# A change to a kernel

A Trainium2 kernel in raw Bass. Each change is traced through the code before it is run; then its result is given, and at the end why.

## The inputs

From the reference program:

~~~python
D_MODEL = 2048
BATCH = 1
SEQ = 256
DEPTH = 1
DEC_BATCH = 8
DEC_SEQ = 1
PAST_LEN = 2048
PAGE_SIZE = 128
N_META = 16
GLA_HEADS = 4
GLA_DK = 128
GLA_DV = 256
GLA_RANK = 16
GLA_TAU = 16.0
GLA_CHUNK = 64
SWA_HEADS = 16
SWA_KV_HEADS = 4
SWA_GROUP = SWA_HEADS // SWA_KV_HEADS
SWA_HD = 64
WINDOW = 128
D_FF = 5632
EPS = 1e-6
GLA_QK = GLA_HEADS * GLA_DK
GLA_V = GLA_HEADS * GLA_DV
SWA_Q = SWA_HEADS * SWA_HD
SWA_KV = SWA_KV_HEADS * SWA_HD
SPLITS = (GLA_QK, GLA_QK, GLA_V, GLA_V, GLA_RANK, SWA_Q, SWA_KV, SWA_KV, D_MODEL, D_MODEL)
IN_PROJ = 2 * GLA_QK + 2 * GLA_V + GLA_RANK + SWA_Q + 2 * SWA_KV + 2 * D_MODEL
kernel_name = "hybrid_gla_swa_macaron_meta_step"
F32 = jnp.float32
_drawn_inputs = setup_inputs
def setup_inputs(seed: int = 0) -> dict:
    key = jax.random.key(seed)
    ks = jax.random.split(key, 32)
    WB = min(WINDOW, PAST_LEN)
    def nrm(k, shape, scale):
        return jax.random.normal(k, shape, F32) * scale
    def gain(k, shape):
        return 1.0 + 0.02 * jax.random.normal(k, shape, F32)
    return {
        "x_prompt": nrm(ks[0], (BATCH, SEQ, D_MODEL), 1.0),
        "x_sample": nrm(ks[1], (DEC_BATCH, DEC_SEQ, D_MODEL), 1.0),
        "cache_meta_k": nrm(ks[2], (DEPTH, DEC_BATCH, N_META, SWA_KV_HEADS, SWA_HD), 1.0),
        "cache_meta_v": nrm(ks[3], (DEPTH, DEC_BATCH, N_META, SWA_KV_HEADS, SWA_HD), 1.0),
        "cache_win_k": nrm(ks[4], (DEPTH, DEC_BATCH, WB, SWA_KV_HEADS, SWA_HD), 1.0),
        "cache_win_v": nrm(ks[5], (DEPTH, DEC_BATCH, WB, SWA_KV_HEADS, SWA_HD), 1.0),
        "state_gla": nrm(ks[6], (DEPTH, DEC_BATCH, GLA_HEADS, GLA_DK, GLA_DV), 1.0),
        "meta_tokens": nrm(ks[7], (N_META, D_MODEL), 1.0),
        "ffn1_norm": gain(ks[8], (DEPTH, D_MODEL)),
        "ffn1_w_in": nrm(ks[9], (DEPTH, D_MODEL, 2 * D_FF), D_MODEL ** -0.5),
        "ffn1_w_out": nrm(ks[10], (DEPTH, D_FF, D_MODEL), D_FF ** -0.5),
        "mix_norm": gain(ks[11], (DEPTH, D_MODEL)),
        "w_in": nrm(ks[12], (DEPTH, D_MODEL, IN_PROJ), D_MODEL ** -0.5),
        "gla_a_up": nrm(ks[13], (DEPTH, GLA_RANK, GLA_QK), GLA_RANK ** -0.5),
        "gla_a_bias": nrm(ks[14], (DEPTH, GLA_QK), 0.1),
        "gla_out_norm": gain(ks[15], (DEPTH, GLA_V)),
        "w_gla_o": nrm(ks[16], (DEPTH, GLA_V, D_MODEL), GLA_V ** -0.5),
        "swa_sinks": nrm(ks[17], (DEPTH, SWA_HEADS), 0.5),
        "w_swa_o": nrm(ks[18], (DEPTH, SWA_Q, D_MODEL), SWA_Q ** -0.5),
        "gate_bias": nrm(ks[19], (DEPTH, 2 * D_MODEL), 0.1),
        "w_out": nrm(ks[20], (DEPTH, D_MODEL, D_MODEL), D_MODEL ** -0.5),
        "ffn2_norm": gain(ks[21], (DEPTH, D_MODEL)),
        "ffn2_w_in": nrm(ks[22], (DEPTH, D_MODEL, 2 * D_FF), D_MODEL ** -0.5),
        "ffn2_w_out": nrm(ks[23], (DEPTH, D_FF, D_MODEL), D_FF ** -0.5),
        "final_norm": gain(ks[24], (D_MODEL,)),
    }
def setup_inputs(seed=0):
    import zlib
    import numpy as np
    out = dict(_drawn_inputs(seed))
    spreads = {}
    factors = {'ffn1_norm': 4.987,
     'gla_out_norm': 59.653,
     'swa_sinks': 64.0,
     'gate_bias': 4.288,
     'ffn2_norm': 21.479,
     'final_norm': 22.479,
     'cache_meta_k': 5.456,
     'cache_meta_v': 4.177,
     'w_swa_o': 3.311}
    for name, (base, spread) in spreads.items():
        noise = np.random.default_rng([zlib.crc32(name.encode()), seed]).standard_normal(out[name].shape)
        drawn = base * np.exp(spread * noise) if base else spread * noise
        out[name] = __import__('jax').numpy.asarray(drawn.astype(out[name].dtype))
    for name, factor in factors.items():
        out[name] = (out[name] * factor).astype(out[name].dtype)
    return out
~~~

## The kernel

This version passes the check below. Parts that the changes do not touch are left out, as marked.

~~~python
from contextlib import ExitStack
import numpy as np
import concourse.bass as bass
from concourse import mybir
ALU = mybir.AluOpType
ACT = mybir.ActivationFunctionType
AX = mybir.AxisListType
F32 = mybir.dt.float32
F32R = mybir.dt.float32r
P = 128
D = 2048
DFF = 5632
KD = D // P
# ... lines 14 to 16 left out
NP_, NS, NM = 256, 8, 16
TR = NP_ + NS
TA = TR + NM
M0 = TR
GH, DK, DV, RANK = 4, 128, 256, 16
TAU = 16.0
CK = 16
NCK = NP_ // CK
NH, HD, WIN = 16, 64, 128
# ... lines 26 to 30 left out
GLA_IN = SWA_IN + 6
GATE_A = GLA_IN + 8
GLA_R = GATE_A + 8
GATE_B = GLA_R + 4
# ... lines 35 to 39 left out
GQ, GK, GV, SQ, SK, SV, KDUP = 0, 4, 8, 16, 24, 26, 28
def build_layer(nc, t):
    ctx = ExitStack()
    with ctx:
# ... lines 44 to 58 left out
        proj = sb("proj", [P, 32, TA])
        rstd = sb("rstd", [P, TA])
        gadT = sb("gadT", [P, TA])
        y3_hi = y_hi[:].rearrange("p (k t) -> p k t", k=KD)
        y3_lo = y_lo[:].rearrange("p (k t) -> p k t", k=KD)
# ... lines 64 to 80 left out
        R = sb("scratch", [P, 6848])
# ... lines 82 to 115 left out
        S = at(3232, GH, DV)
        Pd = at(4256, CK, GH, CK)
        k_tok = at(5280, 512, parts=CK)
        gv_tok = at(5792, 1024, parts=CK)
        a_smp = at(6816, GH, NS)
        kd, edl, eb, qd = (hT[:, GH * i:GH * i + GH, M0:TA] for i in range(4))
        vbuf, dl, attT = proj[:, 16:24, M0:TA], proj[:, 24:28, M0:TA], proj[0:CK, 28:32, M0:TA]
        S0 = R[:, 3136:3136 + 3 * GH * DV].rearrange("p (n h v) -> p n h v", n=3, h=GH)
# ... lines 124 to 127 left out
        r_act, r_sg = a_up[:, 0:TR], gadT[:, 0:TR]
        siga = proj[:, 16:32, 0:TR]
        merged = proj[:, 0:16, 0:TR]
        bank = [ctx.enter_context(nc.psum_tensor(f"bank{i}", [P, 512], F32)) for i in range(8)]
        raw_loaded = [sem("raw_loaded0"), sem("raw_loaded1")]
        hi_split, lo_split = sem("hi_split"), sem("lo_split")
        slab_done, bank_free = sem("slab_done"), sem("bank_free")
# ... lines 135 to 163 left out
        rhi_done, rlo_done, r_sum = sem("rhi_done"), sem("rlo_done"), sem("r_sum")
        n_pick, n_vbc, n_decay, n_state, n_o, n_oT = (
            sem(n) for n in ("n_pick", "n_vbc", "n_decay", "n_state", "n_o", "n_oT"))
        r_sig, siga_done = sem("r_sig"), sem("siga_done")
        r_done = sem("r_done")
# ... lines 169 to 177 left out
        def chunk_cols(c):
            return slice(M0, TA) if c is None else (
                slice(c * CK, (c + 1) * CK) if isinstance(c, int) else bass.ds(c * CK, CK))
        def later(u, n=1):
            return not isinstance(u, int) or u > n
        def key_decay(act, u):
            act.wait_ge(g_dl, u + 1)
            act.activation(edl, dl, ACT.Exp, scale=1.0 / TAU).then_inc(g_edl, 1)
# ... lines 186 to 188 left out
        def start_decay(act, cols, u):
            if later(u, 0):
                act.wait_ge(g_S, 4 * u)
            if later(u):
                act.wait_ge(g_qd, u - 1)
            act.activation(eb, bc[:, :, cols], ACT.Exp, scale=1.0 / TAU).then_inc(g_eb, 1)
        def to_tokens(act, u):
            act.wait_ge(g_vt, u + 1)
            if later(u, 0):
                act.wait_ge(g_kv, u)
            if later(u):
                act.wait_ge(g_o, u - 1)
            act.activation(gv_tok[:, 0:512], bank[4][0:CK, :], ACT.Copy).then_inc(g_vtok, 1)
            act.activation(gv_tok[:, 512:], bank[5][0:CK, :], ACT.Copy).then_inc(g_vtok, 1)
            act.wait_ge(g_kt, u + 1)
            act.activation(k_tok, bank[3][0:CK, :], ACT.Copy).then_inc(g_ktok, 1)
        def out_tile(act, c):
            act.wait_ge(g_o, c + 1)
            act.activation(oT[:, :, chunk_cols(c)], bank[2][:, P:2 * P].rearrange("p (a b) -> p a b", a=8),
                           ACT.Copy).then_inc(g_oT, 1)
# ... lines 209 to 212 left out
        def decay_to_end(dve, c, u):
            if later(u, 0):
                dve.wait_ge(g_kd, u)
            dve.tensor_tensor(dl, bc[:, :, end_col(c)].broadcast_to([P, GH, CK]), bc[:, :, chunk_cols(c)],
                              ALU.subtract).then_inc(g_dl, 1)
        def decayed_keys(dve, c, u):
            if later(u, 0):
                dve.wait_ge(g_kt, u)
            dve.wait_ge(g_edl, u + 1)
            dve.tensor_tensor(kd, proj[:, GK:GK + 4, chunk_cols(c)], edl, ALU.mult).then_inc(g_kd, 1)
# ... lines 223 to 226 left out
        def pair_diffs(dve, c, u):
# ... lines 228 to 230 left out
            dve.tensor_tensor(Pd, by_t(b), by_s(b), ALU.subtract).then_inc(g_diff, 1)
            dve.wait_ge(g_diff, 2 * u - 1)
            dve.tensor_scalar(Pd, Pd, 0.0, None, ALU.min).then_inc(g_diff, 1)
        def pair_products(dve, c, u):
            cols = chunk_cols(c)
            dve.wait_ge(g_exp, u)
            dve.tensor_tensor(Pd, Pd, by_s(proj[:, GK:GK + 4, cols]), ALU.mult).then_inc(g_pk, 1)
            dve.wait_ge(g_pk, u)
            dve.tensor_tensor(Pd, Pd, by_t(proj[:, GQ:GQ + 4, cols]), ALU.mult).then_inc(g_P, 1)
        def attention(dve, u):
            dve.wait_ge(g_att, u)
            dve.tensor_tensor(attT, bank[2][0:CK, 0:GH * CK].rearrange("p (h t) -> p h t", h=GH), causal[:],
                              ALU.mult).then_inc(g_attT, 1)
        def new_state(dve, u):
            dve.wait_ge(g_kv, u + 1)
            if later(u, 0):
                dve.wait_ge(g_o, u)
                dve.wait_ge(g_S, 4 * u)
                dve.wait_ge(g_eb, u + 1)
            for h in range(GH):
                kv = bank[6 + h // 2][:, (h % 2) * DV:(h % 2 + 1) * DV]
                if later(u, 0):
                    dve.scalar_tensor_tensor(S[:, h], S[:, h], eb[:, h, CK - 1:CK], kv, ALU.mult, ALU.add).then_inc(g_S, 1)
                else:
                    dve.tensor_copy(S[:, h], kv).then_inc(g_S, 1)
        def turn(pe, u):
            pe.wait_ge(g_vbuf, u + 1)
            if later(u, 0):
                pe.wait_ge(g_vtok, 2 * u)
            for j in range(8):
                last = pe.transpose(bank[4 + j // 4][0:CK, (j % 4) * P:(j % 4 + 1) * P], vbuf[:, j], ident[:])
            last.then_inc(g_vt, 1)
            pe.wait_ge(g_kd, u + 1)
            if later(u, 0):
                pe.wait_ge(g_ktok, u)
            for h in range(GH):
                last = pe.transpose(bank[3][0:CK, h * DK:(h + 1) * DK], kd[:, h], ident[:])
            last.then_inc(g_kt, 1)
        def attend(pe, u):
            pe.wait_ge(g_P, u)
            if later(u):
                pe.wait_ge(g_oT, u - 1)
            for s in range(CK):
# ... lines 274 to 298 stand in the diff
        def _(sp):
            def load_slab(src, half, b, kt, first=False):
                if not first:
                    sp.wait_ge(lo_split, 2 * half + b - 1)
                sp.dma_start(raw[:, b, 0:kt * P], src).then_inc(raw_loaded[b], 16)
            def load_pairs(w, half0, pairs, kt, i0=0):
                with sp.Fori(i0, pairs) as i:
                    for b in range(2):
                        load_slab(w[bass.ds(i, 1), b], half0 + i, b, kt)
# ... lines 308 to 311 left out
            load_slab(t["w1_in"][0:1, 0], 0, 0, KD, first=True)
            for q in range(1, 4):
                load_tokens(q)
            load_slab(t["w1_in"][0:1, 1], 0, 1, KD, first=True)
# ... lines 316 to 322 left out
            def ffn(w_in, w_out, half0, first=False):
# ... lines 324 to 347 left out
        def _(pool):
# ... lines 349 to 354 left out
            def add_square(h, n_sq, T, tiles=1):
                pool.tensor_tensor(sq[:, 0:T], h, h, ALU.mult).then_inc(sq_done, 1)
# ... lines 357 to 364 left out
            def residual_squares(r, half0, T):
                pool.wait_ge(bank_free, 2 * half0)
                zero_acc(r)
                with pool.Fori(0, KD) as m:
                    pool.wait_ge(bank_free, 2 * half0 + m + 1)
                    pool.wait_ge(acc_done, KD * r + m)
                    add_square(hT[:, bass.ds(m, 1), 0:T], KD * r - KD // 2 + m + 1, T)
            residual_squares(1, SWA_IN - KD // 2, TA)
            pool.wait_ge(bank_free, 2 * GLA_IN)
            pool.dma_start(t["kvT"][:, :, 0:WIN], proj[:, SK:SK + 4, NP_ - WIN:NP_]).then_inc(kv_out, 16)
            pool.dma_start(t["kvT"][:, :, WIN:], proj[:, SK:SK + 4, M0:TA]).then_inc(kv_out, 16)
# ... lines 376 to 389 left out
            pool.wait_ge(vwin_loaded, 16 * (1 + NS))
            pool.dma_start(t["winv"], v_win).then_inc(win_out, 16)
            pool.wait_ge(win_out, 32)
            pool.wait_ge(swa_pe, 1)
            pool.dma_start(v_meta_s, t["v_meta"]).then_inc(vmeta_loaded, 16)
            pool.wait_ge(prep_dve, 9)
            pool.tensor_copy(vbuf, proj[:, GV:GV + 8, M0:TA]).then_inc(g_vbuf, 1)
            def store_state(u):
# ... lines 398 to 415 stand in the diff
            for u in range(NS):
                b = u % 3
                if u >= 3:
                    pool.wait_ge(s0_stored[b], 16 * (u // 3))
                pool.dma_start(S0[:, b], t["state_in"][u]).then_inc(s0_loaded[b], 16)
                if u >= 2:
                    store_state(u - 2)
            for u in range(NS - 2, NS):
                store_state(u)
            pool.wait_ge(on_std, GH)
            for j in range(8):
                if j >= 4:
                    pool.wait_ge(on_g, j - 3)
                pool.tensor_tensor(rsum[:, j % 4], y3_hi[:, j].bitcast(F32), y3_lo[:, j].bitcast(F32),
# ... lines 430 to 432 left out
                pool.tensor_tensor(ow[:, j % 4], ow[:, j % 4], rsum[:, j % 4], ALU.mult).then_inc(on_g, 1)
# ... lines 434 to 436 left out
        def _(act):
            def split_hi(half, b, kt, first=False):
                act.wait_ge(raw_loaded[b], 16 * (half + 1))
                if not first:
                    act.wait_ge(slab_done, 2 * half + b - 1)
                act.activation(w_hi[:, b, 0:kt * P], raw[:, b, 0:kt * P], ACT.Copy).then_inc(hi_split, 1)
# ... lines 443 to 450 left out
            def ffn(half0, f0, s_hi, T, r_next=None, x_next=None, kt_after=KD):
                for c in range(CH):
                    h0 = half0 + c * (FC + KD // 2)
                    def inner(i, kt_next):
                        half, f = h0 + i, f0 + c * FC + i
                        split_hi(half + 1, 0, kt_next)
                        act.wait_ge(bank_free, 2 * half + 1)
                        act.activation(sig[:, 0:T], a_n[:, 0:T], ACT.Sigmoid).then_inc(sig_done, 1)
                        split_hi(half + 1, 1, kt_next)
                        act.wait_ge(s_done, f + 1)
                        act.activation(s_hi[:, bass.ds(i, 1), 0:T], s32[:, 0:T], ACT.Copy).then_inc(shi_done, 1)
# ... lines 462 to 466 left out
                    def outer(i, kt_next, split=True):
                        for b in range(2):
                            if split:
                                split_hi(h1 + i + 1, b, kt_next)
                            if last and x_next is not None:
                                act.wait_ge(bank_free, 2 * (h1 + i) + b + 1)
# ... lines 473 to 520 left out
            for u in range(8):
                half = GLA_IN + u
                split_hi(half + 1, 0, KD)
                if u == 0:
                    act.wait_ge(vtr_done, 1)
                    act.activation(v_tok, bank[2][:].rearrange("p (a b) -> p a b", a=2), ACT.Copy).then_inc(vtok_done, 1)
                    act.activation(v_meta, bank[3][0:NM, 0:256], ACT.Copy).then_inc(vtok_done, 1)
                    act.activation(v_new, bank[4][0:NS, 0:256], ACT.Copy).then_inc(vtok_done, 1)
# ... lines 529 to 534 left out
            act.activation(k_new, proj[:, SK:SK + 2, NP_:TR], ACT.Copy).then_inc(knew_done, 1)
            act.wait_ge(qpad_done, 1)
            for gp in range(2):
                for jp in range(2):
# ... lines 539 to 542 left out
                    act.activation(dst, src, ACT.Copy).then_inc(qpad_done, 1)
            def gate_a(half, m):
                act.activation(siga[:, m], siga[:, m], ACT.Sigmoid, bias=gbias[:, 0, m]).then_inc(siga_done, 1)
            for e in range(8):
# ... lines 547 to 562 left out
                act.wait_ge(bank_free, 2 * half + b + 1)
                gate_a(half, slice(e, e + 1))
                if e == 2:
                    act.wait_ge(kwin_loaded, 32)
                    act.wait_ge(knew_done, 1)
                    act.activation(kT_win[:, :, :, WIN].rearrange("p b g -> p g b"), k_new, ACT.Copy).then_inc(knew_done, 1)
                if e == 3:
                    act.wait_ge(swa_pe, 1)
                    act.activation(sT, bank[2][:, 0:P], ACT.Copy).then_inc(swa_act, 1)
                    act.activation(sT_meta, bank[3][0:NM, 0:P], ACT.Copy).then_inc(swa_act, 1)
# ... lines 573 to 576 left out
                if e == 5:
                    act.wait_ge(prep_dve, 9)
                    act.activation(a_smp, bc[:, :, NP_:TR], ACT.Exp, scale=1.0 / TAU).then_inc(prep_act, 1)
                    key_decay(act, 0)
                    start_decay(act, slice(M0, TA), 0)
                if e == 6:
                    act.wait_ge(swa_pe, 3)
                    act.activation(pTs, bank[3][:, 0:P], ACT.Copy).then_inc(swa_act, 1)
                    act.activation(pTs_meta, bank[3][0:NM, P:2 * P], ACT.Copy).then_inc(swa_act, 1)
                    key_decay(act, 1)
            act.wait_ge(swa_pe, 4)
            for gp in range(2):
# ... lines 589 to 626 stand in the diff
                if u >= 2:
                    act.wait_ge(n_vbc, u - 1)
                act.activation(pick[:, u % 2], ones[0:32 + NS, :], ACT.Copy,
                               scale=pick_scale[0:32 + NS, u:u + 1]).then_inc(n_pick, 1)
            act.activation(v_split.rearrange("p (a b) -> p a b", a=8),
                           ones[0:32 + NS, :].unsqueeze(1).broadcast_to([32 + NS, 8, P]), ACT.Copy,
                           scale=0.0).then_inc(nv_zero, 1)
            act.wait_ge(nv_tr, 1)
            act.wait_ge(nv_zero, 1)
            for q in range(2):
                act.activation(v_split[0:NS, 512 * q:512 * q + 512], bank[4 + q][0:NS, :], ACT.Copy).then_inc(nv_hi, 1)
            pick_token(0)
            for u in range(NS):
                half, b = GATE_B + u // 2, u % 2
# ... lines 641 to 651 stand in the diff
            act.wait_ge(n_o, NS)
            act.activation(oT[:, :, NP_ + NS - 1], bank[3][:, 0:8], ACT.Copy).then_inc(n_oT, 1)
            act.wait_ge(n_oT, NS)
            act.wait_ge(g_oT, NCK)
            act.wait_ge(s0_stored[2], 16 * 2)
            for h in range(GH):
                act.activation(osq[h // 2][:, h % 2 * 2:h % 2 * 2 + 2], oT[:, 2 * h:2 * h + 2, :], ACT.Square).then_inc(on_sq, 1)
            for h in range(GH):
                half, b = GATE_B + 4 + h // 2, h % 2
                split_hi(half + 1, b, KD)
                if h == 0:
                    act.wait_ge(s0_stored[0], 16 * 3)
                    for g in range(GH):
                        act.wait_ge(on_sum, g + 1)
                        act.activation(ostd[:, g], bank[2 + g][:, 0:TR], ACT.Sqrt, bias=eps[:, 0:1],
                                       scale=1.0 / DV).then_inc(on_std, 1)
                if h:
                    for q in range(2 * h - 2, 2 * h):
                        act.wait_ge(on_g, q + 1)
                        act.activation(y3_hi[:, q], ow[:, q % 4], ACT.Copy).then_inc(ohi_done, 1)
                act.wait_ge(bank_free, 2 * half + b + 1)
                gate_b(4 + h)
            for q in range(2 * GH - 2, 2 * GH):
                act.wait_ge(on_g, q + 1)
                act.activation(y3_hi[:, q], ow[:, q % 4], ACT.Copy).then_inc(ohi_done, 1)
            with act.Fori(0, 6) as i:
                for b in range(2):
                    split_hi(MERGE1 + i + 1, b, KD)
            def merged_hi(q):
                act.wait_ge(merged_done, 4 * q if q else KD)
                act.activation(x_hi[:, 4 * q:4 * q + 4, 0:TR], merged[:, 4 * q:4 * q + 4, :], ACT.Copy).then_inc(mhi_done, 1)
            for i in range(4):
                half = MERGE2 + i
                split_hi(half + 1, 0, KD)
                act.wait_ge(bank_free, 2 * half + 1)
                act.activation(sigb, gb_n, ACT.Sigmoid, bias=gbias[:, 1, i:i + 1]).then_inc(sigb_done, 1)
# ... lines 688 to 692 left out
            def w_out(i):
                for b in range(2):
                    split_hi(W_OUT + i + 1, b, KD)
                    act.wait_ge(bank_free, 2 * (W_OUT + i) + b + 1)
# ... lines 697 to 703 left out
        def _(dve):
            def split_lo(half, b, kt):
                dve.wait_ge(hi_split, 2 * half + b + 1)
                dve.tensor_tensor(w_lo[:, b, 0:kt * P], raw[:, b, 0:kt * P], w_hi[:, b, 0:kt * P].bitcast(F32),
                                  ALU.subtract).then_inc(lo_split, 1)
            def tile_lo(r, m, x, T, n):
                dve.wait_ge(xhi_done, n)
                dve.scalar_tensor_tensor(x[1][:, m, 0:T], hT[:, m, 0:T], gains[:, r, m],
                                         x[0][:, m, 0:T].bitcast(F32), ALU.mult, ALU.subtract).then_inc(xlo_done, 1)
            def inverse(r, T):
                dve.wait_ge(std_done, r + 1)
                dve.reciprocal(rstd[:, 0:T], std[:, 0:T]).then_inc(rstd_done, 1)
# ... lines 716 to 809 left out
            def out_lo(u):
                g, q0 = u // 2, (u % 2) * WIN
                dve.wait_ge(sohi_done, 2 * u + 2)
                for jp in range(2):
                    src = bank[6][0:HD, :].rearrange("p (j e q) -> p e j q", j=2, e=2)[:, jp]
                    rows, tiles = slice(64 * jp, 64 * jp + 64), slice(8 + 2 * g, 10 + 2 * g)
                    dve.tensor_tensor(y3_lo[rows, tiles, q0:q0 + WIN], src,
                                      y3_hi[rows, tiles, q0:q0 + WIN].bitcast(F32), ALU.subtract).then_inc(solo_done, 1)
# ... lines 818 to 826 left out
            def gate_a(half, b, m):
                dve.wait_ge(slab_done, 2 * half + b + 1)
                dve.tensor_tensor(siga[:, m], bank[b][:, 0:TR], rstd[:, 0:TR], ALU.mult).then_inc(bank_free, 1)
                split_lo(half + 1, b, KD)
# ... lines 831 to 833 left out
            for e in range(8):
# ... lines 835 to 843 left out
                if e == 4:
# ... lines 845 to 852 left out
                    dve.tensor_scalar(stat[:, 3:4], stat[:, 2:3], -1.0, None, ALU.mult).then_inc(swa_dve, 1)
                    dve.tensor_tensor(stat[:, 4:5], sink_bh[:], stat[:, 2:3], ALU.subtract).then_inc(swa_dve, 1)
                if e == 5:
# ... lines 856 to 860 left out
                    dve.tensor_scalar(ssc, ssc, stat[:, 8:9], None, ALU.mult).then_inc(swa_dve, 1)
                    dve.wait_ge(prep_dve, 4)
                    dve.wait_ge(prep_act, 6)
                    dve.tensor_tensor(spl, mnz, spl, ALU.subtract).then_inc(prep_dve, 1)
                    dve.wait_ge(prep_dve, 5)
                    dve.wait_ge(scan_loaded, 16)
                    for h in range(GH):
                        dve.tensor_tensor_scan(bc[:, h], scan_keep, spl[:, h], 0.0, ALU.mult,
                                               ALU.add).then_inc(prep_dve, 1)
                    dve.wait_ge(prep_dve, 9)
                    decay_to_end(dve, None, 0)
                if e == 6:
                    dve.wait_ge(win_out, 32)
                    decayed_keys(dve, None, 0)
                    decay_to_end(dve, 0, 1)
            decayed_keys(dve, 0, 1)
            dve.wait_ge(swa_pe, 4)
            pair_diffs(dve, 0, 1)
            dve.wait_ge(swa_act, 10)
            for gp in range(2):
                for jp in range(2):
                    hi, src = decode_out(gp, jp, y3_hi)
                    lo, _ = decode_out(gp, jp, y3_lo)
# ... lines 884 to 923 stand in the diff
                dve.tensor_tensor(v_split[32:32 + NS, 512 * q:512 * q + 512], bank[4 + q][0:NS, :],
                                  v_split[0:NS, 512 * q:512 * q + 512].bitcast(F32), ALU.subtract).then_inc(nv_lo, 1)
            dve.wait_ge(g_vbuf, NCK + 1)
            for u in range(NS):
                half, b = GATE_B + u // 2, u % 2
                dve.wait_ge(n_vbc, u + 1)
                for h in range(GH):
                    dve.wait_ge(n_decay, 4 * u + h + 1)
                    dve.scalar_tensor_tensor(S0[:, u % 3, h], bank[4 + h // 2][:, (h % 2) * DV:(h % 2 + 1) * DV],
                                             proj[:, GK + h, NP_ + u:NP_ + u + 1], S0[:, u % 3, h],
                                             ALU.mult, ALU.add).then_inc(n_state, 1)
                dve.wait_ge(slab_done, 2 * half + b + 1)
                dve.tensor_tensor(merged[:, 8 + u], bank[b][:, 0:TR], rstd[:, 0:TR], ALU.mult).then_inc(bank_free, 1)
                split_lo(half + 1, b, KD)
            def gated_norm(h):
                dve.wait_ge(on_rs, h + 1)
                for q in range(2):
# ... lines 941 to 943 left out
                    dve.scalar_tensor_tensor(ow[:, j % 4], oT[:, j], onorm[:, j:j + 1], ors[:, h], ALU.mult,
                                             ALU.mult).then_inc(on_w, 1)
            def branch_lo(h):
                for j in range(2 * h, 2 * h + 2):
                    dve.wait_ge(ohi_done, j + 1)
                    dve.tensor_tensor(y3_lo[:, j], ow[:, j % 4], y3_hi[:, j].bitcast(F32), ALU.subtract).then_inc(olo_done, 1)
            dve.wait_ge(rlo_done, 8)
            for h in range(GH):
                half, b = GATE_B + 4 + h // 2, h % 2
                if h == 0:
                    dve.wait_ge(n_o, NS)
# ... lines 955 to 962 left out
                dve.wait_ge(slab_done, 2 * half + b + 1)
                dve.tensor_tensor(merged[:, 4 + h], bank[b][:, 0:TR], rstd[:, 0:TR], ALU.mult).then_inc(bank_free, 1)
# ... lines 965 to 971 left out
            with dve.Fori(0, 6) as i:
                for b in range(2):
                    n, half = 2 * i + b, MERGE1 + i
                    dve.wait_ge(slab_done, 2 * half + b + 1)
                    dve.tensor_tensor(m1, siga[:, bass.ds(n + 4, 1)], bank[b][:, 0:TR], ALU.mult).then_inc(m_step, 1)
                    dve.tensor_tensor(m2, merged[:, bass.ds(n + 4, 1)], bank[2 + b][:, 0:TR], ALU.mult).then_inc(bank_free, 1)
                    dve.wait_ge(m_step, n + 1)
                    dve.wait_ge(bank_free, 2 * half + b + 1)
                    dve.tensor_tensor(merged[:, bass.ds(n + 4, 1)], m1, m2, ALU.add).then_inc(merged_done, 1)
                    split_lo(half + 1, b, KD)
                    dve.wait_ge(merged_done, n + 1)
            def merged_lo(q):
                dve.wait_ge(mhi_done, q if q else 4)
                dve.tensor_tensor(x_lo[:, 4 * q:4 * q + 4, 0:TR], merged[:, 4 * q:4 * q + 4, :],
                                  x_hi[:, 4 * q:4 * q + 4, 0:TR].bitcast(F32), ALU.subtract).then_inc(mlo_done, 1)
            for i in range(4):
                half = MERGE2 + i
                dve.wait_ge(slab_done, 2 * half + 1)
                dve.tensor_tensor(gb_n, bank[0][:, 0:TR], rstd[:, 0:TR], ALU.mult).then_inc(bank_free, 1)
# ... lines 991 to 994 left out
                dve.wait_ge(slab_done, 2 * half + 2)
                dve.tensor_tensor(m1, siga[:, i], bank[1][:, 0:TR], ALU.mult).then_inc(m_step, 1)
                dve.wait_ge(sigb_done, 13 + i)
                dve.tensor_tensor(m2, sigb, bank[3][:, 0:TR], ALU.mult).then_inc(bank_free, 1)
                dve.wait_ge(m_step, 13 + i)
                dve.wait_ge(bank_free, 2 * half + 2)
# ... lines 1001 to 1005 left out
            with dve.Fori(0, KD // 2) as i:
                for b in range(2):
                    m = bass.ds(2 * i + b, 1)
                    dve.wait_ge(slab_done, 2 * (W_OUT + i) + b + 1)
                    dve.tensor_tensor(hT[:, m, 0:TR], bank[b][:, 0:TR], hT[:, m, 0:TR], ALU.add).then_inc(bank_free, 1)
                    split_lo(W_OUT + i + 1, b, KD)
                    tile_lo(2, m, (y3_hi, y3_lo), TR, 2 * KD + 2 * i + b + 1)
            inverse(2, TR)
            ffn(FFN2, FT, x_hi, x_lo, TR)
            inverse(3, TR)
            for m in range(KD):
                dve.scalar_tensor_tensor(hT[:, m, 0:TR], hT[:, m, 0:TR], gains[:, 3, m:m + 1], rstd[:, 0:TR],
# ... lines 1018 to 1024 stand in the diff
                        ready(k)
# ... lines 1026 to 1039 stand in the diff
                    pe.wait_ge(consts_loaded, 16 * N_CONST)
                    pe.wait_ge(acc2_done, KD // 2)
                    pe.matmul(bank[7][:, 0:T], ones[:], acc2[:, 0:T], start=True, stop=False)
                pe.matmul(bank[7][:, 0:T], ones[:], acc[:, 0:T], start=(r > 0), stop=True).then_inc(sumsq_done, 1)
            def tiles_of_norm(r):
                def ready(k):
                    pe.wait_ge(xlo_done, KD * r + k + 1)
                return ready
            def ffn(half0, f0, x, s, T, r):
                for c in range(CH):
                    h0 = half0 + c * (FC + KD // 2)
                    i0 = 0
                    if c == 0:
                        slab(h0, 0, KD, x, T, ready=tiles_of_norm(r), first=half0 == 0)
                        sum_squares(r, T)
                        slab(h0, 1, KD, x, T, first=half0 == 0)
                        i0 = 1
                    with pe.Fori(i0, FC) as i:
                        for b in range(2):
                            slab(h0 + i, b, KD, x, T)
                    h1 = h0 + FC
                    slab(h1, 0, FC, s, T, ready=lambda k: pe.wait_ge(slo_done, f0 + c * FC + k + 1))
                    slab(h1, 1, FC, s, T)
                    with pe.Fori(1, KD // 2) as i:
                        for b in range(2):
                            slab(h1 + i, b, FC, s, T)
# ... lines 1066 to 1071 left out
            for k in range(KD):
                cols = slice(k * RANK, k * RANK + P)
# ... lines 1074 to 1081 left out
            def values_to_rows():
                pe.wait_ge(bank_free, 2 * GLA_IN)
# ... lines 1084 to 1112 left out
            def weigh_values(u):
                g = u // 2
                cols = slice(g * HD, (g + 1) * HD)
# ... lines 1116 to 1134 left out
            for e in range(8):
# ... lines 1136 to 1147 left out
                if e == 3:
                    pe.wait_ge(knew_done, 2)
                    pe.wait_ge(qpad_done, 5)
                    for b in range(NS):
                        for g in range(2):
                            cols = slice(b * NH + 8 * g, b * NH + 8 * g + 8)
                            pe.matmul(bank[2][:, cols], kT_win[:, b, g, 1:WIN + 1], q_pad[:, b, 8 * g:8 * g + 8], start=True, stop=True)
                            last = pe.matmul(bank[3][0:NM, cols], kT_meta[:, g, b, :], q_pad[:, b, 8 * g:8 * g + 8], start=True, stop=True)
# ... lines 1156 to 1165 left out
                if e == 7:
                    pe.wait_ge(swa_act, 6)
                    turn(pe, 0)
                    pe.wait_ge(vwin_loaded, 16 * (1 + NS))
                    pe.wait_ge(vmeta_loaded, 16)
                    for b in range(NS):
                        for g in range(2):
                            cols = slice(b * NH + 8 * g, b * NH + 8 * g + 8)
                            pe.matmul(bank[2][:, cols], v_win[:, b, g * P:(g + 1) * P], pTs[:, cols], start=True, stop=False)
# ... lines 1175 to 1223 stand in the diff
                    pe.wait_ge(n_oT, NS)
                    for g in range(GH):
                        pe.wait_ge(on_sq, g + 1)
                        pe.matmul(bank[2 + g][:, 0:TR], ones[:], osq[g // 2][:, g % 2 * 2], start=True, stop=False)
                        pe.matmul(bank[2 + g][:, 0:TR], ones[:], osq[g // 2][:, g % 2 * 2 + 1], start=False, stop=True).then_inc(on_sum, 1)
            def branches(half, b, ready=None):
                n = 2 * half + b
                pe.wait_ge(bank_free, n - 1)
                product(bank[2 + b][:, 0:TR], b, range(8, 16), y, TR, n)
                product(bank[b][:, 0:TR], b, range(8), y, TR, n, ready).then_inc(slab_done, 1)
            pe.wait_ge(solo_done, 16)
            pe.wait_ge(on_std, GH)
            branches(MERGE1, 0, ready=lambda k: pe.wait_ge(olo_done, k + 1))
            branches(MERGE1, 1)
            with pe.Fori(1, 6) as i:
                for b in range(2):
                    branches(MERGE1 + i, b)
            for i in range(4):
                slab(MERGE2 + i, 0, KD, x, TR)
                branches(MERGE2 + i, 1)
            pe.wait_ge(bank_free, 2 * W_OUT - 1)
            product(bank[0][:, 0:TR], 0, (*range(4, KD), *range(4)), x, TR, 2 * W_OUT,
                    ready=lambda k: pe.wait_ge(mlo_done, k // 4 or 4)).then_inc(slab_done, 1)
            slab(W_OUT, 1, KD, x, TR)
            with pe.Fori(1, KD // 2) as i:
# ... lines 1249 to 1280 left out
    both = _slabs(_np, cat([x["w_gla_o"][0], x["w_swa_o"][0]], 0), KD)
# ... lines 1282 to 1335 left out
~~~

## The check

Each version is built for the chip and then run in the instruction-level simulator with its race detector on. The run must end, and the outputs must be finite and agree with the reference within bounds. A version can fail by a data race, a semaphore race, a deadlock, NaN or inf, wrong values, a read of memory that it has not written, or a refusal by the build. The simulator fills memory that was never written with NaN and refuses most reads of bytes that still belong to an earlier tile. The race detector takes semaphore waits and drains, with what follows from them, as order. Queue order serves between TensorE's matmuls and transposes, except in the row-tile case below; on another engine it does not order a compute instruction's write after an earlier compute instruction's read, whatever the distance. It also counts as data races, when nothing orders them, two engines on one PSUM bank and 32-partition quadrant, reads included; two matmuls from different row tiles of one tiling mode into one bank and quadrant; and two Pool instructions in which different Q7 cores both read or both write the same 16 partitions, the cores being counted from each operand's start partition. A wait on an engine's compute instruction covers its earlier compute instructions. Most reads of SBUF or PSUM bytes last written under another tensor's name are refused, padding included.

## Change 1, to the kernel above

~~~diff
--- before.py
+++ after.py
@@ -274,25 +274,31 @@
                 last = pe.matmul(bank[2][0:CK, 0:GH * CK], onehot[:, s], Pd[:, s].rearrange("p h t -> p (h t)"),
                                  start=(s == 0), stop=(s == CK - 1))
             last.then_inc(g_att, 1)
-        def keys_by_values(pe, u):
-            if later(u, 0):
+        def keys_by_values(pe, u, h):
+            if h == 0:
+                if later(u, 0):
+                    pe.wait_ge(g_S, 4 * u)
+                pe.wait_ge(g_ktok, u + 1)
+                pe.wait_ge(g_vtok, 2 * u + 2)
+            last = pe.matmul(bank[6 + h // 2][:, (h % 2) * DV:(h % 2 + 1) * DV], k_tok[:, h * DK:(h + 1) * DK],
+                             gv_tok[:, h * DV:(h + 1) * DV], start=True, stop=True)
+            if h == GH - 1:
+                last.then_inc(g_kv, 1)
+        def outputs(pe, u, n):
+            if n == 0:
+                pe.wait_ge(g_qd, u)
                 pe.wait_ge(g_S, 4 * u)
-            pe.wait_ge(g_ktok, u + 1)
-            pe.wait_ge(g_vtok, 2 * u + 2)
-            for h in range(GH):
-                last = pe.matmul(bank[6 + h // 2][:, (h % 2) * DV:(h % 2 + 1) * DV], k_tok[:, h * DK:(h + 1) * DK],
-                                 gv_tok[:, h * DV:(h + 1) * DV], start=True, stop=True)
-            last.then_inc(g_kv, 1)
-        def outputs(pe, u):
-            pe.wait_ge(g_qd, u)
-            pe.wait_ge(g_attT, u)
-            for h in range(GH):
-                for q in range(2):
-                    out = bank[2][:, P + (2 * h + q) * CK:P + (2 * h + q + 1) * CK]
-                    pe.matmul(out, S[:, h, q * P:(q + 1) * P], qd[:, h], start=True, stop=False)
-                    last = pe.matmul(out, gv_tok[:, h * DV + q * P:h * DV + (q + 1) * P], attT[:, h],
-                                     start=False, stop=True)
-            last.then_inc(g_o, 1)
+                pe.wait_ge(g_attT, u)
+            if n == 1:
+                pe.wait_ge(g_vtok, 2 * u + 2)
+            j, h, q = n // 2, n // 4, n // 2 % 2
+            out = bank[2][:, P + j * CK:P + (j + 1) * CK]
+            if n % 2 == 0:
+                pe.matmul(out, S[:, h, q * P:(q + 1) * P], qd[:, h], start=True, stop=False)
+            else:
+                last = pe.matmul(out, gv_tok[:, j * P:(j + 1) * P], attT[:, h], start=False, stop=True)
+                if n == 15:
+                    last.then_inc(g_o, 1)
         block = ctx.enter_context(nc.Block())
         N_CONST = 12
         @block.sync
@@ -398,18 +404,21 @@
                 pool.wait_ge(n_state, 4 * (u + 1))
                 pool.wait_ge(n_o, u + 1)
                 pool.dma_start(t["state_s"][u], S0[:, u % 3]).then_inc(s0_stored[u % 3], 16)
-            def operands(c):
-                cols = chunk_cols(c)
+            def values(c):
                 pool.wait_ge(g_vt, c + 1)
-                pool.tensor_copy(vbuf, proj[:, GV:GV + 8, cols]).then_inc(g_vbuf, 1)
+                pool.tensor_copy(vbuf, proj[:, GV:GV + 8, chunk_cols(c)]).then_inc(g_vbuf, 1)
+            def queries(c):
                 pool.wait_ge(g_eb, c + 2)
-                if not isinstance(c, int) or c:
+                if later(c, 0):
                     pool.wait_ge(g_o, c)
-                pool.tensor_tensor(qd, proj[:, GQ:GQ + 4, cols], eb, ALU.mult).then_inc(g_qd, 1)
-            operands(0)
-            operands(1)
-            with pool.Fori(2, NCK) as c:
-                operands(c)
+                pool.tensor_tensor(qd, proj[:, GQ:GQ + 4, chunk_cols(c)], eb, ALU.mult).then_inc(g_qd, 1)
+            values(0)
+            values(1)
+            queries(0)
+            with pool.Fori(1, NCK - 1) as c:
+                values(c + 1)
+                queries(c)
+            queries(NCK - 1)
             pool.wait_ge(g_S, 4 * (NCK + 1))
             pool.dma_start(t["state_p"], S).then_inc(state_out, 16)
             pool.wait_ge(state_out, 16)
@@ -589,38 +598,40 @@
                 for jp in range(2):
                     dst, src = decode_out(gp, jp, y3_hi)
                     act.activation(dst, src, ACT.Copy).then_inc(swa_act, 1)
-            to_tokens(act, 1)
             pair_decay(act, 1)
-            start_decay(act, chunk_cols(0), 1)
-            def chunk(half, b, c, more=True):
+            key_decay(act, 2)
+            def is_in(u):
+                return not isinstance(u, int) or u <= NCK
+            def chunk(half, b, c, gate):
+                to_tokens(act, c + 1)
+                start_decay(act, chunk_cols(c), c + 1)
                 split_hi(half + 1, b, KD)
-                if more:
-                    key_decay(act, c + 2)
+                if is_in(c + 2):
                     pair_decay(act, c + 2)
+                if is_in(c + 3):
+                    key_decay(act, c + 3)
+                gate(half, b, c)
                 out_tile(act, c)
-                if more:
-                    to_tokens(act, c + 2)
-                    start_decay(act, chunk_cols(c + 1), c + 2)
-            def chunk_and_gate_a(i):
-                for b in range(2):
-                    half = GATE_A + 4 + i
-                    chunk(half, b, 2 * i + b)
-                    act.wait_ge(bank_free, 2 * half + b + 1)
-                    gate_a(half, bass.ds(8 + 2 * i + b, 1))
-            chunk_and_gate_a(0)
+            def gate_a_slab(half, b, c):
+                act.wait_ge(bank_free, 2 * half + b + 1)
+                gate_a(half, slice(c + 8, c + 9) if isinstance(c, int) else bass.ds(c + 8, 1))
+            def gate_r_slab(half, b, c):
+                m = c - 8
+                act.wait_ge(bank_free, 2 * half + b + 1)
+                act.activation(r_sg, r_act, ACT.Sigmoid).then_inc(r_sig, 1)
+                act.wait_ge(r_done, m + 1)
+                act.activation(y3_hi[:, slice(m, m + 1) if isinstance(m, int) else bass.ds(m, 1)], r_act,
+                               ACT.Copy).then_inc(rhi_done, 1)
+            for b in range(2):
+                chunk(GATE_A + 4, b, b, gate_a_slab)
             with act.Fori(1, 4) as i:
-                chunk_and_gate_a(i)
-            def chunk_and_gate_r(i, last=False):
-                for b in range(2):
-                    half, m = GLA_R + i, 2 * i + b
-                    chunk(half, b, 8 + m, more=not (last and b))
-                    act.wait_ge(bank_free, 2 * half + b + 1)
-                    act.activation(r_sg, r_act, ACT.Sigmoid).then_inc(r_sig, 1)
-                    act.wait_ge(r_done, m + 1)
-                    act.activation(y3_hi[:, bass.ds(m, 1)], r_act, ACT.Copy).then_inc(rhi_done, 1)
-            with act.Fori(0, 3) as i:
-                chunk_and_gate_r(i)
-            chunk_and_gate_r(3, last=True)
+                for b in range(2):
+                    chunk(GATE_A + 4 + i, b, 2 * i + b, gate_a_slab)
+            with act.Fori(4, 7) as i:
+                for b in range(2):
+                    chunk(GATE_A + 4 + i, b, 2 * i + b, gate_r_slab)
+            for b in range(2):
+                chunk(GATE_A + 4 + 7, b, NCK - 2 + b, gate_r_slab)
             def gate_b(m):
                 act.activation(merged[:, m], merged[:, m], ACT.Sigmoid, bias=gbias[:, 1, m:m + 1]).then_inc(sigb_done, 1)
             def pick_token(u):
@@ -641,11 +652,11 @@
                 act.wait_ge(s0_loaded[u % 3], 16 * (u // 3 + 1))
                 for h in range(GH):
                     act.activation(S0[:, u % 3, h], S0[:, u % 3, h], ACT.Copy, scale=a_smp[:, h, u:u + 1]).then_inc(n_decay, 1)
+                if u + 1 < NS:
+                    pick_token(u + 1)
                 if u:
                     act.wait_ge(n_o, u)
                     act.activation(oT[:, :, NP_ + u - 1], bank[3][:, 0:8], ACT.Copy).then_inc(n_oT, 1)
-                if u + 1 < NS:
-                    pick_token(u + 1)
                 split_hi(half + 1, b, KD)
                 act.wait_ge(bank_free, 2 * half + b + 1)
                 gate_b(8 + u)
@@ -884,40 +895,47 @@
                     dve.tensor_tensor(lo, src, hi.bitcast(F32), ALU.subtract).then_inc(swa_dve, 1)
             new_state(dve, 0)
             pair_products(dve, 0, 1)
-            def chunk(half, b, c, more=True):
-                if more:
-                    decay_to_end(dve, c + 1, c + 2)
+            decay_to_end(dve, 1, 2)
+            decayed_keys(dve, 1, 2)
+            def is_in(u):
+                return not isinstance(u, int) or u <= NCK
+            def tile(m):
+                return slice(m, m + 1) if isinstance(m, int) else bass.ds(m, 1)
+            def chunk(half, b, c, gate):
+                dve.wait_ge(slab_done, 2 * half + b + 1)
+                dve.tensor_tensor(siga[:, tile(c + 8)] if gate is None else r_act, bank[b][:, 0:TR], rstd[:, 0:TR],
+                                  ALU.mult).then_inc(bank_free, 1)
+                if later(c, 0):
+                    new_state(dve, c)
                 attention(dve, c + 1)
-                if more:
+                if is_in(c + 2):
                     pair_diffs(dve, c + 1, c + 2)
-                    decayed_keys(dve, c + 1, c + 2)
                 split_lo(half + 1, b, KD)
-                if more:
+                if is_in(c + 3):
+                    decay_to_end(dve, c + 2, c + 3)
+                if is_in(c + 2):
                     pair_products(dve, c + 1, c + 2)
-                new_state(dve, c + 1)
-            def chunk_and_gate_a(i):
-                for b in range(2):
-                    half = GATE_A + 4 + i
-                    dve.wait_ge(slab_done, 2 * half + b + 1)
-                    dve.tensor_tensor(siga[:, bass.ds(8 + 2 * i + b, 1)], bank[b][:, 0:TR], rstd[:, 0:TR], ALU.mult).then_inc(bank_free, 1)
-                    chunk(half, b, 2 * i + b)
-            chunk_and_gate_a(0)
+                if is_in(c + 3):
+                    decayed_keys(dve, c + 2, c + 3)
+                if gate is not None:
+                    gate(c - 8)
+            def silu_r(m):
+                dve.wait_ge(r_sig, m + 1)
+                dve.tensor_tensor(r_act, r_act, r_sg, ALU.mult).then_inc(r_done, 1)
+                dve.wait_ge(rhi_done, m + 1)
+                dve.tensor_tensor(y3_lo[:, tile(m)], r_act, y3_hi[:, tile(m)].bitcast(F32), ALU.subtract).then_inc(rlo_done, 1)
+                dve.wait_ge(rlo_done, m + 1)
+            for b in range(2):
+                chunk(GATE_A + 4, b, b, None)
             with dve.Fori(1, 4) as i:
-                chunk_and_gate_a(i)
-            def chunk_and_gate_r(i, last=False):
-                for b in range(2):
-                    half, m = GLA_R + i, 2 * i + b
-                    dve.wait_ge(slab_done, 2 * half + b + 1)
-                    dve.tensor_tensor(r_act, bank[b][:, 0:TR], rstd[:, 0:TR], ALU.mult).then_inc(bank_free, 1)
-                    chunk(half, b, 8 + m, more=not (last and b))
-                    dve.wait_ge(r_sig, m + 1)
-                    dve.tensor_tensor(r_act, r_act, r_sg, ALU.mult).then_inc(r_done, 1)
-                    dve.wait_ge(rhi_done, m + 1)
-                    dve.tensor_tensor(y3_lo[:, bass.ds(m, 1)], r_act, y3_hi[:, bass.ds(m, 1)].bitcast(F32), ALU.subtract).then_inc(rlo_done, 1)
-                    dve.wait_ge(rlo_done, m + 1)
-            with dve.Fori(0, 3) as i:
-                chunk_and_gate_r(i)
-            chunk_and_gate_r(3, last=True)
+                for b in range(2):
+                    chunk(GATE_A + 4 + i, b, 2 * i + b, None)
+            with dve.Fori(4, 7) as i:
+                for b in range(2):
+                    chunk(GATE_A + 4 + i, b, 2 * i + b, silu_r)
+            for b in range(2):
+                chunk(GATE_A + 4 + 7, b, NCK - 2 + b, silu_r)
+            new_state(dve, NCK)
             dve.wait_ge(nv_tr, 1)
             for q in range(2):
                 dve.wait_ge(nv_hi, 2)
@@ -1018,7 +1036,7 @@
                                          ALU.mult, ALU.mult).then_inc(y_done, 1)
         @block.tensor
         def _(pe):
-            def product(out, b, ks, x, T, n, ready=None):
+            def product(out, b, ks, x, T, n, ready=None, beside=None):
                 pe.wait_ge(hi_split, n + 1)
                 for k in ks:
                     if ready is not None:
@@ -1026,14 +1044,18 @@
                     w = w_hi[:, b, k * P:(k + 1) * P]
                     pe.matmul(out, w, x[0][:, k, 0:T], start=(k == ks[0]), stop=False)
                     pe.matmul(out, w, x[1][:, k, 0:T], start=False, stop=False)
+                    if beside is not None:
+                        beside(k)
                 pe.wait_ge(lo_split, n + 1)
                 for k in ks:
                     last = pe.matmul(out, w_lo[:, b, k * P:(k + 1) * P], x[0][:, k, 0:T], start=False, stop=(k == ks[-1]))
+                    if beside is not None and k != ks[-1]:
+                        beside(len(ks) + k)
                 return last
-            def slab(half, b, kt, x, T, ready=None, first=False):
+            def slab(half, b, kt, x, T, ready=None, first=False, beside=None):
                 if not first:
                     pe.wait_ge(bank_free, 2 * half + b - 1)
-                product(bank[b][:, 0:T], b, range(kt), x, T, 2 * half + b, ready).then_inc(slab_done, 1)
+                product(bank[b][:, 0:T], b, range(kt), x, T, 2 * half + b, ready, beside).then_inc(slab_done, 1)
             def sum_squares(r, T):
                 pe.wait_ge(acc_done, KD * (r + 1))
                 if r == 0:
@@ -1175,49 +1197,55 @@
                             last = pe.matmul(bank[2][:, cols], v_meta_s[:, b, g * P:(g + 1) * P], pTs_meta[:, cols], start=False, stop=True)
                     last.then_inc(swa_pe, 1)
             turn(pe, 1)
-            keys_by_values(pe, 0)
-            def chunk(c, more=True):
+            for h in range(GH):
+                keys_by_values(pe, 0, h)
+            def chunk_and_slab(half, b, c, first=False):
+                def beside(i):
+                    if i < 16:
+                        outputs(pe, c, i)
+                    elif i % 2 and i < 24:
+                        keys_by_values(pe, c, (i - 16) // 2)
+                slab(half, b, KD, x, TR, beside=None if first else beside)
                 attend(pe, c + 1)
-                keys_by_values(pe, c + 1)
-                outputs(pe, c + 1)
-                if more:
+                if not isinstance(c, int) or c + 1 < NCK:
                     turn(pe, c + 2)
-            def chunk_and_gate_a(i):
-                for b in range(2):
-                    slab(GATE_A + 4 + i, b, KD, x, TR)
-                    chunk(2 * i + b)
-            chunk_and_gate_a(0)
-            with pe.Fori(1, 4) as i:
-                chunk_and_gate_a(i)
-            with pe.Fori(0, 3) as i:
-                for b in range(2):
-                    slab(GLA_R + i, b, KD, x, TR)
-                    chunk(8 + 2 * i + b)
-            slab(GLA_R + 3, 0, KD, x, TR)
-            chunk(NCK - 2)
-            slab(GLA_R + 3, 1, KD, x, TR)
-            chunk(NCK - 1, more=False)
+            chunk_and_slab(GATE_A + 4, 0, 0, first=True)
+            chunk_and_slab(GATE_A + 4, 1, 1)
+            with pe.Fori(1, 8 - 1) as i:
+                for b in range(2):
+                    chunk_and_slab(GATE_A + 4 + i, b, 2 * i + b)
+            for b in range(2):
+                chunk_and_slab(GATE_A + 4 + 7, b, NCK - 2 + b)
+            for n in range(16):
+                outputs(pe, NCK, n)
+            for h in range(GH):
+                keys_by_values(pe, NCK, h)
             pe.wait_ge(g_vtok, 2 * NCK + 2)
             for j in range(8):
                 last = pe.transpose(bank[4 + j // 4][0:NS, (j % 4) * P:(j % 4 + 1) * P], proj[:, GV + j, NP_:TR], ident[:])
             last.then_inc(nv_tr, 1)
-            def decode_outputs(u):
-                pe.wait_ge(n_state, 4 * u + 4)
-                if u:
-                    pe.wait_ge(n_oT, u)
-                for h in range(GH):
-                    for q in range(2):
-                        last = pe.matmul(bank[3][:, 2 * h + q:2 * h + q + 1], S0[:, u % 3, h, q * P:(q + 1) * P],
-                                         proj[:, GQ + h, NP_ + u:NP_ + u + 1], start=True, stop=True)
-                last.then_inc(n_o, 1)
+            def decode_outputs(u, n):
+                if n == 0:
+                    pe.wait_ge(n_state, 4 * u + 4)
+                    if u:
+                        pe.wait_ge(n_oT, u)
+                h, q = n // 2, n % 2
+                last = pe.matmul(bank[3][:, n:n + 1], S0[:, u % 3, h, q * P:(q + 1) * P],
+                                 proj[:, GQ + h, NP_ + u:NP_ + u + 1], start=True, stop=True)
+                if n == 7:
+                    last.then_inc(n_o, 1)
             pe.wait_ge(nv_lo, 2)
             for u in range(NS):
                 pe.wait_ge(n_pick, u + 1)
+                if u:
+                    pe.wait_ge(n_state, 4 * u)
                 for q in range(2):
                     last = pe.matmul(bank[4 + q][:], pick[:, u % 2], v_split[:, 512 * q:512 * q + 512], start=True, stop=True)
                 last.then_inc(n_vbc, 1)
-                slab(GATE_B + u // 2, u % 2, KD, x, TR)
-                decode_outputs(u)
+                slab(GATE_B + u // 2, u % 2, KD, x, TR,
+                     beside=(lambda i: decode_outputs(u - 1, i // 2) if i % 2 and i < 16 else None) if u else None)
+            for n in range(8):
+                decode_outputs(NS - 1, n)
             for h in range(GH):
                 slab(GATE_B + 4 + h // 2, h % 2, KD, x, TR)
                 if h == 0:
~~~

### Trace

1. Hunks in order:
   - `keys_by_values(pe, u, h)` and `outputs(pe, u, n)` are cut into single matmuls. Banks 6/7 and 2; g_S, g_ktok, g_vtok, g_kv, g_qd, g_attT, g_o. The outputs gain waits on g_S and g_vtok.
   - Pool `operands` splits into `values` and `queries` (vbuf, qd; g_vbuf, g_qd).
   - ACT chunk order changes: `to_tokens` and `start_decay` first, `out_tile` last, `key_decay` one unit further ahead.
   - ACT decode: `pick_token(u + 1)` moves before the n_o wait.
   - DVE chunk order changes: `new_state(c)` comes at the next slab, and `decayed_keys` runs one unit ahead.
   - PE `product` and `slab` take `beside`, and the chunk and decode matmuls go inside slabs. `decode_outputs(u, n)` runs one slab late, and a wait on n_state precedes the broadcast (banks 3, 4, 5).

2. Index coverage of `beside`. The high phase calls i=0..15, so outputs n=0..15. The low phase calls `beside(len(ks) + k)` for k=0..14, i=16..30, and 17, 19, 21, 23 give h=0..3. For n=5: j=2, h=1, q=0, columns P+32 to P+48 and `gv_tok[:, 256:384]`, equal to the old `h * DV + q * P`. n=15 increments g_o. Decode: i=1,3..15 gives n=0..7. The lambda with `u - 1` is used inside its own iteration. Nothing is dropped.

3. Do interleaved accumulation groups disturb each other? The slab group is open in bank 0 or 1. The pair n, n+1 is open in bank 2 only, and the next start in bank 2 comes after its stop. Keys go to banks 6/7 as single start/stop matmuls. The Trainium skill's PSUM page says a first_mm clears bits only in its own bank and quadrants, so the open slab group keeps its bits. Decode writes bank 3, also alone. Closed.

4. First trip. Before the chunks: PE does turn(1) and keys(0), g_kv=1. DVE does new_state(0), g_S=4, pair_products(0,1) after g_exp 1, then `decay_to_end(dve, 1, 2)` (wait g_kd 2, met) and decayed_keys(1,2), needing g_kt 2 (turn(1)) and g_edl 3. ACT runs pair_decay(1), then key_decay(2), which waits g_dl 3. No circle: g_exp 1 comes before g_dl 3 on both sides. The call of to_tokens for unit 0 is in left-out lines, unchanged.
   PE: slab 0, attend(1) on g_P 1, turn(2): g_vbuf 3 from values(1), g_vtok 4 from ACT `to_tokens(act, c + 1)` with g_kv 1, g_kd 3 from decayed_keys(1,2), g_ktok 2. All reachable.

5. Slab 1: outputs(1,0) waits g_qd 1, g_S 4, g_attT 1. queries(0) waits g_eb 2, from start_decay(1) in ACT chunk 0. g_attT 1 comes from DVE chunk 0 after slab 0 and attend(1). Keys(1) waits g_S 4, g_ktok 2, g_vtok 4. ACT out_tile(0) waits g_o 1, from slab 1. Does ACT block there on something it must still supply? Slab 1's high split was made before chunk 0, as split_hi runs two slabs ahead, so no.

6. Middle, c=6. PE slab 6 needs g_qd 6, g_S 24, g_attT 6: queries(5), new_state(5), attention(6), all in chunk-5 work. ACT chunk 6: to_tokens(7) waits g_kv 7 and g_o 6 (slab 6), g_vt and g_kt 8 (turn(7), after slab 5). start_decay(7) waits g_S 28, from DVE new_state(6) after slab_done 6, with g_eb 7 from ACT chunk 5. pair_decay(8) waits for DVE pair_diffs(7,8), behind attention(7), behind attend(7), which needs g_oT 6 from out_tile(5) in ACT chunk 5. key_decay(9) waits g_dl 10, from decay_to_end(8,9), behind split_lo, whose hi_split was issued earlier in ACT chunk 6. DVE decayed_keys(8,9) waits g_kt 9 (turn(8), after slab 6, with g_kd 9 from DVE chunk 5) and g_edl 10. Then silu follows gate_r for c≥8, and gate_r precedes out_tile. No cycle.

7. Overwrites of one-deep buffers:
   - gv_tok and k_tok: ACT rewrites after g_kv c+1 and g_o c, which cover keys(c) and outputs(c).
   - S: `dve.wait_ge(g_o, u)` covers the PE read.
   - eb: g_S 4u covers DVE and g_qd u-1 covers Pool.
   - qd: g_o c.
   - vbuf: g_vt c+1.
   - kd: g_kt u. dl and edl: decay_to_end waits g_kd u, which implies the earlier edl was consumed after dl was read.
   - attT(c+1): g_att c+1 is on a PE instruction after outputs(c).
   - Pd: attention(c+1) has waited for attend(c+1) before pair_diffs starts.
   - r_act and r_sg: DVE waits rlo_done m+1 before the next evacuation.

8. PSUM banks between engines. Bank 2: attend(c+1) waits g_oT c, so out_tile(c-1) has finished; DVE reads after g_att; outputs wait g_attT before the first write; ACT reads after g_o. Banks 6/7: keys(c) waits g_S 4c, covering DVE's reads in new_state(c-1). Banks 3/4/5: turn waits g_vtok and g_ktok. Bank 2 at attend(1): g_P 1 follows the DVE decode reads and, via g_exp 1, those of ACT. Ordered.

9. Last trips. is_in holds for c+3=16 at c=13 (symbolic, true), fails at c=14; c+2=16 holds at 14. turn(16) follows slab 14. Pool's loop 1..14 makes values 2..15, so g_vbuf=17, matching `g_vbuf, NCK + 1`; queries(15) brings g_qd to 16. After slab 15 and attend(16), outputs(16) waits g_S 64 from new_state(15) and g_vtok 34 from to_tokens(16), and keys(16) brings g_kv to 17. new_state(16) brings g_S to 68, the value Pool waits for.

10. Order lost: formerly g_o 16 implied keys(16) was done; now keys(16) follows outputs(16). Who relied on it? Pool's S0 load over S, k_tok and part of gv_tok waits g_S 68, and new_state(16) waits g_kv 17 and g_o 16. `pick_token(0)` is behind nv_tr, which follows keys(16) on PE. The zeroing of v_split follows only out_tile(15). Its address is in left-out lines; at 1024 columns it cannot share gv_tok (5792 to 6816) without meeting S0, which reaches 6208 and is in use alongside v_split. In the lower scratch the late keys reads do not touch it. No printed overlap, a small residue.

11. Decode. The broadcast for u writes banks 4/5 after the new `pe.wait_ge(n_state, 4 * u)`, replacing the wait decode_outputs used to supply. decode(u-1) in slab u waits n_state 4u and n_oT u-1. ACT iteration u waits n_o u after pick_token(u+1); that pick waits n_vbc u, the last reader of the same slot, issued at PE iteration u-1. For u=3: Pool's load 3 needs store(0), needing n_o 1 from slab 1; ACT iteration 3 is reached through n_o 2 from slab 2. Load 7 needs store(4), n_o 5, slab 5. No circle. Could S0[u%3] be reloaded before decode reads it? The store waits n_o u+1 and the reload waits the store.
    After the loop decode(7) waits n_state 32 and n_oT 7, ACT then adds n_oT 8, and DVE's GK overwrite has `dve.wait_ge(n_o, NS)` before it.

12. Forecast. Riskiest is the S read moved into the next slab while DVE updates S in place; `dve.wait_ge(g_o, u)` and the g_S wait at n=0 close it. The reordered waits have no cycle in first, middle or last trips. The unseen place of v_split is the main remaining doubt. A pass is expected.

Verdict before the run: it passes the check (chance of passing: 85 in 100).

### Result

The version passed the check.

## Why change 1 passed

A near version failed with a data race:

~~~text
PsumBankConflict: PSUM bank conflict (core 0): DVE READ(bank2) and the earlier PE WRITE(bank2) both use PSUM bank 2, partitions 0-31, and nothing orders them: the earlier instruction is PE instruction #8466 and engine DVE is only synchronized with PE instructions through #8451.
Prior Instruction I-8565 :  PE Matmult wait:S[g_S]>=4 out=[dt.float32@bank2_set+128:[[512, 128], [1, 16]]] in=[dt.float32@hT_set+3624:[[4480, 128], [1, 16]], dt.float32@scratch_set+3232:[[6848, 128], [1, 128]]] start_tensor_calc=True stop_tensor_calc=False tile_size=(128, 128) tile_position=(0, 0) 
[cut]
~~~

From that version to this one:

~~~diff
--- before.py
+++ after.py
@@ -289,6 +289,6 @@
                 pe.wait_ge(g_qd, u)
                 pe.wait_ge(g_S, 4 * u)
+                pe.wait_ge(g_attT, u)
             if n == 1:
-                pe.wait_ge(g_attT, u)
                 pe.wait_ge(g_vtok, 2 * u + 2)
             j, h, q = n // 2, n // 4, n // 2 % 2
~~~

The tightest place is bank 2. `attention(dve, u)` reads `bank[2][0:CK, 0:GH * CK]`, and `outputs(pe, u, 0)` then writes the same bank from column 128. The columns differ, but both accesses touch partitions 0-31, and the check counts bank and quadrant.

`pe.wait_ge(g_attT, u)` under `if n == 0` keeps the write behind the DVE read. The near version held that wait until `n == 1`, so the first matmul ran on g_qd and g_S alone. Neither covers the read: g_S reaches `4 * u` in `new_state(dve, u - 1)`, ahead of `attention(dve, u)` on DVE, and g_qd comes from Pool's `queries(u - 1)`, whose waits on g_eb and g_o do not follow `attention(dve, u)` either.

The message fits. It names a PE write to bank 2 at +128 with `S[g_S]>=4`, which is u=1, n=0, against a DVE read of bank 2. That read is `attention(dve, 1)`, likely, since DVE is synchronized with PE only through #8451 while the write is #8466. The old `outputs` also waited on g_attT before its first matmul.

The deciding rule is stated by the check and by the message. The Trainium skill's PSUM page agrees: a TensorE write together with a VectorE read on one bank and quadrant raises `PSUM_COLLISION`, disjoint columns included. The near version on a chip: not run.

The trace in hindsight. The forecast was right. Step 8 decided it with "outputs wait g_attT before the first write", the exact line by which the near version differs. The recount agrees: g_S 24 for c=6, g_vtok 34, g_kv 17 and g_S 68 at the end. Step 12 ranked the S read as riskiest and left the bank 2 wait unranked, though step 8 had closed it. Step 10 rested on the left-out address of v_split. The pass shows no race there in the simulator.

To carry over. When a matmul group is split so that its waits are spread over single instructions, check that the wait guarding a PSUM bank stands before the first write to that bank and quadrant, even if the first matmul does not read the data that the wait announces.
